# A change to a kernel

A Trainium2 kernel in raw Bass. Each change is traced through the code before it is run; then its result is given, and at the end why.

## The inputs

From the reference program:

~~~python
D_MODEL = 1024
BATCH = 1
SEQ = 512
DEPTH = 1
HEAD_DIM = 64
RWKV_HEADS = 16
RWKV_DIM = RWKV_HEADS * HEAD_DIM
DECAY_LORA = 64
AAA_LORA = 64
GATE_LORA = 160
GN_EPS = HEAD_DIM * 1e-5
RWKV_IN = 3 * RWKV_DIM + DECAY_LORA + AAA_LORA + GATE_LORA
DIL_GROUPS = ((128, 1), (512, 4), (2048, 16))
HEADS_PER_GROUP = 4
ATTN_HEADS = 3 * HEADS_PER_GROUP
ATTN_DIM = ATTN_HEADS * HEAD_DIM
ATTN_OUT_DIM = HEADS_PER_GROUP * HEAD_DIM
IN_SPLITS = (RWKV_DIM, RWKV_DIM, RWKV_DIM, DECAY_LORA, AAA_LORA, GATE_LORA,
             ATTN_DIM, ATTN_DIM, ATTN_DIM, D_MODEL, D_MODEL)
N_IN = RWKV_IN + 3 * ATTN_DIM + 2 * D_MODEL
MEM_LEN = 256
XATTN_HEADS = 4
XATTN_HEAD_DIM = D_MODEL // XATTN_HEADS
FFN_DIM = 4 * D_MODEL
NORM_EPS = 1e-6
DEPTH_2 = 2
F_WIDTH = D_MODEL
F_GROUP_DIM = 128
F_GROUPS = F_WIDTH // F_GROUP_DIM
RET_HEADS = 4
RET_DK = D_MODEL // RET_HEADS
RET_DV = D_MODEL // RET_HEADS
RET_QK = RET_HEADS * RET_DK
RET_V = RET_HEADS * RET_DV
CHUNK = 128
N_MOD = 6
def setup_inputs(seed=0):
    out = dict(first_inputs(seed))
    for name, value in second_inputs(seed + 1).items():
        if name != "x":
            out[name + "_2"] = value
    return out
def setup_inputs(seed=0):
    import zlib
    import numpy as np
    out = dict(_drawn_inputs(seed))
    spreads = {}
    factors = {'norm_mix_g': 3.945,
     'w2': 3.452,
     'a0': 4.133,
     'k_k': 5.35,
     'k_a': 3.173,
     'gn_w': 8.0,
     'gn_b': 8.0,
     'norm_x_g': 8.0,
     'norm_mem_g': 8.0,
     'norm_ffn_g': 3.089,
     'norm1_g_2': 7.319,
     'norm2_g_2': 6.045,
     'conv_b_2': 6.457,
     'final_g_2': 2.843}
    for name, (base, spread) in spreads.items():
        noise = np.random.default_rng([zlib.crc32(name.encode()), seed]).standard_normal(out[name].shape)
        drawn = base * np.exp(spread * noise) if base else spread * noise
        out[name] = __import__('jax').numpy.asarray(drawn.astype(out[name].dtype))
    for name, factor in factors.items():
        out[name] = (out[name] * factor).astype(out[name].dtype)
    return out
~~~

## The kernel

This version passes the check below. Parts that the changes do not touch are left out, as marked.

~~~python
from contextlib import ExitStack
import numpy as np
import concourse.bass as bass
from concourse import mybir
P = 128
F32 = mybir.dt.float32
F32R = mybir.dt.float32r
ALU = mybir.AluOpType
ACT = mybir.ActivationFunctionType
AX_X = mybir.AxisListType.X
D = 1024
S = 512
M = 256
KT = D // P
TC = S // P
# ... lines 16 to 19 left out
XH = 4
# ... lines 21 to 25 left out
BANKS = 4
# ... lines 27 to 49 left out
class Plan:
    def __init__(self):
        self.tiles, self.stages, self.source, self.conv, self.splits = [], {}, [], [], {}
# ... lines 53 to 55 left out
    def plain(self, name, weight, layer, col, n, row=0, k=KT, src="A1"):
        start, per = len(self.tiles), UNIT // P
        for j in range(n):
            blocks = []
            for i in range(k):
                b = j * k + i
                if b % per == 0:
                    self.unit("blocks", weight, layer, row, col, k, b, min(per, n * k - b))
                blocks.append((len(self.source) - 1, P * (b % per), i))
            self.tiles.append(dict(blocks=blocks, src=src, rows=False))
        self.stages[name] = (start, len(self.tiles))
    def pairs(self, name, one, other, n):
        start = len(self.tiles)
        for j in range(n):
            for weight, layer, col, src in (one, other):
                u = self.unit("blocks", weight, layer, 0, col + P * j, KT, 0, KT)
                self.tiles.append(dict(blocks=[(u, P * i, i) for i in range(KT)], src=src, rows=False))
        self.stages[name] = (start, len(self.tiles))
    def token_major(self, name, weight, layer, col, cols, token_tiles, src="A1"):
        start = len(self.tiles)
        for c0 in range(0, cols, 512):
            w = min(512, cols - c0)
            per = UNIT // w
            us = [self.unit("rows", weight, layer, per * P * q, col + c0, w, per) for q in range(KT // per)]
            for t in range(token_tiles):
                self.tiles.append(dict(blocks=[(us[i // per], w * (i % per), i) for i in range(KT)], src=src,
                                       rows=True, width=w, token=t, col=c0))
        self.stages[name] = (start, len(self.tiles))
    def beside_attention(self, first, last):
        for t in range(self.stages[first][0], self.stages[last][1]):
            self.tiles[t]["bank"] = BANKS - 1
    def place(self):
        on, uses, nxt = {}, [0] * BANKS, 0
        for t, T in enumerate(self.tiles):
            b = T.setdefault("bank", nxt)
            nxt = (b + 1) % BANKS
            uses[b] += 1
            T["use"], T["previous"] = uses[b], on.get(b)
            on[b] = t
            T["on"] = dict(on)
    def split(self, name, buf, n, free_after, but=0):
        self.splits[name] = (len(self.conv), len(self.conv) + n)
        for j in range(n):
            self.conv.append((buf, j, self.stages[free_after][1] - but if free_after else 0))
def make_plan():
    p = Plan()
    p.split("n_mix", "A1", 8, None)
# ... lines 103 to 105 left out
    p.split("y_attn", "YA", 2, None)
# ... lines 107 to 110 left out
    p.split("y_rwkv", "A2", 8, None)
# ... lines 112 to 115 left out
    p.split("merged", "A1", 8, "gate_r")
    p.plain("mix_out", "w_out", 0, 0, 8)
    p.split("n_mem", "A2", 8, "rwkv_out")
    p.plain("mem_k", "xa_wkv", 0, 0, 8, src="A2")
    p.token_major("mem_v", "xa_wkv", 0, 1024, 1024, 2, src="A2")
    p.split("n_x", "A1", 8, "mix_out")
# ... lines 122 to 127 stand in the diff
        p.plain(f"up{c}", "ffn_w1", 0, P * a, n)
        p.split(f"hidden{c}", "A2", n, before)
        p.plain(f"down{c}", "ffn_w2", 0, 0, 8, row=P * a, k=n, src="A2")
        before = f"down{c}"
    for l in range(LAYERS):
        p.split(f"n1_{l}", "A1", 8, "up3" if l == 0 else "ff_in0_2")
        p.plain(f"fourier_in{l}", "w_in_2", l, 0, 8)
        p.split(f"fourier{l}", "A2", 8, before)
        p.pairs(f"fourier_out{l}", ("w_in_2", l, 5120, "A1"), ("w_fourier_2", l, 0, "A2"), 8)
        for h in range(XH):
# ... lines 138 to 141 left out
        p.split(f"ret{l}", "A2", 8, f"fourier_out{l}")
        p.pairs(f"ret_out{l}", ("w_in_2", l, 6144, "A1"), ("w_ret_2", l, 0, "A2"), 8)
        p.split(f"m{l}", "A1", 8, f"ret_out{l}", 1)
        p.plain(f"out{l}", "w_out_2", l, 0, 8)
        p.split(f"n2_{l}", "A1", 8, f"out{l}")
        before = f"ret_out{l}"
        for c, (a, n) in enumerate(chunks_of(FF2)):
            p.pairs(f"ff_in{l}_{c}", ("ffn_up_2", l, P * a, "A1"), ("ffn_up_2", l, P * (FF2 + a), "A1"), n)
            p.split(f"ff{l}_{c}", "A2", n, before)
# ... lines 151 to 156 left out
def build_program(nc, plan, ap, out):
    tiles, stages, conv, splits = plan.tiles, plan.stages, plan.conv, plan.splits
    n_units = len(plan.source)
    last_block = {}
    for t, T in enumerate(tiles):
        for i, (u, _, _) in enumerate(T["blocks"]):
            last_block[u] = (t, i)
    UNIT_FREE, within = {}, 0
    for u in sorted(last_block):
        t, i = last_block[u]
        if i == len(tiles[t]["blocks"]) - 1:
# ... lines 168 to 172 left out
    with ctx:
# ... lines 174 to 176 left out
        def sem(name):
            if name not in sems:
                sems[name] = ctx.enter_context(nc.semaphore(name))
            return sems[name]
# ... lines 181 to 196 left out
        banks = [ctx.enter_context(nc.psum_tensor(f"bank{i}", [P, 512], F32)) for i in range(8)]
        free_at = [0]
        def take(*shape):
            n = 1
            for x in shape:
                n *= x
            a = arena[:, free_at[0]:free_at[0] + n]
            free_at[0] += n
            assert free_at[0] <= ARENA, (free_at[0], ARENA)
            if len(shape) == 2:
                return a.rearrange("p (a b) -> p a b", b=shape[1])
            if len(shape) == 3:
                return a.rearrange("p (a b c) -> p a b c", b=shape[1], c=shape[2])
            return a
# ... lines 211 to 251 left out
        PT = take(1280)
# ... lines 253 to 256 left out
        YB = take(KT, S)
# ... lines 258 to 261 left out
        XQ = YB
        XP = take(TC, M)
        XPT = take(2, S)
        x_stat = take(TC, 4)
# ... lines 266 to 309 left out
            return tiles[t]["bank"]
        def evacuated(eng, t):
            eng.wait_ge(sem(f"bank_free{bank_of(t)}"), tiles[t]["use"])
        def all_evacuated(eng, stage):
            for t in tiles[stages[stage][1] - 1]["on"].values():
# ... lines 315 to 318 left out
        NOW = list(range(stages["qk1"][0], stages["v1"][1])), list(range(stages["lora"][0], stages["rkv0"][1]))
# ... lines 320 to 323 left out
        def slot_tiles(it, part):
            ts = NOW[0] + NOW[1]
# ... lines 326 to 329 left out
                for i, (u, _, _) in enumerate(tiles[t]["blocks"]):
# ... lines 331 to 392 left out
        for l in range(LAYERS):
            if l:
                REQUESTS += [(stages[f"ff_out{l - 1}_{len(chunks_of(FF2)) - 1}"][1] - 1, TC)]
            for hd in range(XH):
                before = f"ret_k{l}_{hd + 1}" if hd + 1 < XH else f"ret_g{l}_{hd}"
                REQUESTS += [(stages[before][1] - 1, TC)]
            REQUESTS += [(stages[f"out{l}"][1] - 1, TC)]
        REQUESTS += [(len(tiles) - 1, TC)]
        @block.sync
        def _(sp):
            first_up = min(u for u, _, _ in tiles[stages["up0"][0]]["blocks"])
# ... lines 404 to 419 left out
        def _(pool):
            done = [0]
            def low_weights(end):
                for u in range(done[0], min(end, n_units)):
# ... lines 424 to 427 left out
                    for c in range(0, UNIT, UNIT // 4):
                        cols = slice(c, c + UNIT // 4)
                        ins = nc.gpsimd.tensor_tensor(w_lo[:, k, cols], w_raw[:, k, cols], w_hi[:, k, cols].bitcast(F32),
                                                      ALU.subtract)
                    ins.then_inc(sem("w_low"), 1)
                done[0] = max(done[0], min(end, n_units))
            nc.gpsimd.memset(exponent[:], -0.5).then_inc(sem("exponent_set"), 1)
            pool.wait_ge(sem("exponent_set"), 1)
            for r, (t, cols) in enumerate(REQUESTS):
                low_weights(max(u for u, _, _ in tiles[t]["blocks"]) + 1 + AHEAD if t is not None else AHEAD)
                pool.wait_ge(sem("stats_ready"), r + 1)
                if r >= 2:
                    pool.wait_ge(sem("spread"), r - 1)
# ... lines 441 to 444 left out
        def _(pe):
            seen = {"low": 0, "weights": 0}
            def tile(t, first_conv, n=S, only=None):
                T = tiles[t]
                if T["previous"] is not None and not only:
                    evacuated(pe, T["previous"])
                src = acts[T["src"]]
                dst = banks[bank_of(t)]
                for i, (u, col, k) in enumerate(T["blocks"]):
                    if only is not None and i != only:
                        continue
                    if u + 1 > seen["weights"]:
                        pe.wait_ge(sem("w_low"), u + 1)
                        seen["weights"] = u + 1
                    if first_conv + k + 1 > seen["low"]:
                        pe.wait_ge(sem("low_done"), first_conv + k + 1)
                        seen["low"] = first_conv + k + 1
                    s = u % RING
                    first, last = i == 0, i == len(T["blocks"]) - 1
                    if T["rows"]:
                        w = T["width"]
                        xs = [src[:, q, k, T["token"] * P:(T["token"] + 1) * P] for q in range(2)]
                        wh, wl = w_hi[:, s, col:col + w], w_lo[:, s, col:col + w]
                        o = dst[:, 0:w]
                        nc.tensor.matmul(o, xs[0], wh, start=first, stop=False)
                        nc.tensor.matmul(o, xs[0], wl, start=False, stop=False)
                        mm = nc.tensor.matmul(o, xs[1], wh, start=False, stop=last)
                    else:
                        wh, wl = w_hi[:, s, col:col + P], w_lo[:, s, col:col + P]
                        xh, xl = src[:, 0, k, 0:n], src[:, 1, k, 0:n]
                        o = dst[:, 0:n]
                        nc.tensor.matmul(o, wh, xh, start=first, stop=False)
                        nc.tensor.matmul(o, wh, xl, start=False, stop=False)
                        mm = nc.tensor.matmul(o, wl, xh, start=False, stop=last)
                    if last_block[u] == (t, i) and not last:
                        mm.then_inc(sem("unit_used"), 1)
                if last:
                    mm.then_inc(sem("tile_done"), 1)
# ... lines 483 to 492 left out
            def sum_last(name, n=S):
                s = squares_before(name) + KT - 1
                pe.wait_ge(sem("sq_used"), s)
                pe.wait_ge(sem("stats_ready"), requests[0])
                for c in range(n // P):
                    cols = slice(c * P, (c + 1) * P)
                    nc.tensor.matmul(banks[5][:, c:c + 1], square_sum[:, cols], ones[:, 0:1], start=(c == 0), stop=False,
                                     skip_group_check=True)
                pe.wait_ge(sem("sq_ready"), s + 1)
                for c in range(n // P):
                    cols = slice(c * P, (c + 1) * P)
                    mm = nc.tensor.matmul(banks[5][:, c:c + 1], squares[:, s % 2, cols], ones[:, 0:1], start=False,
                                          stop=True, skip_group_check=True)
                mm.then_inc(sem("sq_used"), 1)
            def spread(bank, n=S, per=1, first=0, again=False):
                requests[0] += not again
                r = requests[0] - 1
                pe.wait_ge(sem("inverse_ready"), r + 1)
                for c in range(n // P):
                    for i in range(per):
                        w = P // per
                        at = first + per * c + i
                        mm = nc.tensor.matmul(bank[w * i:w * (i + 1), c * P:(c + 1) * P],
# ... lines 516 to 525 stand in the diff
                    tile(t, splits[split][0], n)
                if norm:
                    sum_last(norm)
                    spread(banks[4])
            def pair_stage(name, one, other, done=0):
                t0, t1 = stages[name]
                for t in range(t0 + done, t1):
                    tile(t, splits[(one, other)[(t - t0) % 2]][0])
            pe.wait_ge(sem("ld_table"), 16)
            for j in range(KT):
# ... lines 536 to 542 stand in the diff
            def scores(it):
                hh, c = it // TC, it % TC
                if it >= 1:
                    pe.wait_ge(sem("att_scored"), it)
                else:
                    pe.wait_ge(sem("low_done"), splits["n_mix"][1])
                if c == 0 and hh % 2 == 0:
                    for t in range(*stages[f"qk{hh // 2}"]):
                        evacuated(pe, t)
# ... lines 552 to 560 left out
            def turn(it):
# ... lines 562 to 564 left out
                for n, _ in enumerate(att_blocks(it)):
# ... lines 566 to 568 left out
            def weigh(it):
# ... lines 570 to 577 left out
                for n, (g, kc) in enumerate(bl):
# ... lines 579 to 582 left out
            for it in range(4 * TC + 1):
# ... lines 584 to 586 left out
                if it == 1:
                    all_evacuated(pe, "v0")
# ... lines 589 to 611 left out
            def side(name, p):
# ... lines 613 to 632 left out
                elif name in ("kb", "vb"):
                    spread(b, per=2)
# ... lines 635 to 643 left out
            n_mix = splits["n_mix"][0]
            tile(t0, n_mix)
# ... lines 646 to 648 left out
            tile(t0 + 1, n_mix)
            side("ks", 0)
            side("kb", 0)
            tile(t0 + 2, n_mix)
            side("bo", 0)
            for p in range(PAIRS):
                piece = [0]
                def pieces(n):
                    for _ in range(n):
                        if piece[0] < KT * len(beside(p)):
                            tile(beside(p)[piece[0] // KT], n_mix, only=piece[0] % KT)
# ... lines 660 to 769 left out
            t0, t1 = stages["attn_out"]
# ... lines 771 to 778 left out
            for t in range(t0 + 4, t1):
                tile(t, splits["y_attn"][0])
            stage("gate_r", "n_mix")
            stage("rwkv_out", "y_rwkv")
            for i, t in enumerate(range(*stages["mix_out"])):
                tile(t, splits["merged"][0])
                if i == 4:
                    sum_last("mem", M)
                    spread(banks[4], M)
            for t in range(*stages["mem_k"]):
# ... lines 789 to 820 stand in the diff
                for d in range(2):
                    for m in range(2):
# ... lines 823 to 829 stand in the diff
                    k = i % ADA
                    mm = nc.tensor.matmul(banks[6][:, i:i + 1], ADA_SUM[:, k * P:(k + 1) * P], ones[:, 0:1],
                                          start=True, stop=True)
                mm.then_inc(sem("ada_summed"), 1)
            for c, _ in enumerate(chunks_of(FF1)):
                for name, split in ((f"up{c}", "n_ffn"), (f"down{c}", f"hidden{c}")):
                    opened = 0
                    if name == "up0":
                        opened = 3
                        opening(name, split, opened)
                    for t in range(*stages[name]):
                        if t >= stages[name][0] + opened:
                            tile(t, splits[split][0])
                        i = t - stages["up0"][0] - 2
# ... lines 844 to 846 left out
            sum_last("final")
# ... lines 848 to 858 left out
            spread(banks[4], first=TC)
            spread(banks[7], again=True)
            for l in range(LAYERS):
# ... lines 862 to 909 left out
                for hd in range(XH):
                    n = XH * l + hd
# ... lines 912 to 920 left out
                    if hd + 1 < XH:
# ... lines 922 to 931 left out
                    if hd + 1 < XH:
# ... lines 933 to 937 left out
                    if hd + 1 < XH:
# ... lines 939 to 945 left out
                    if hd + 1 < XH:
# ... lines 947 to 949 left out
                    spread(banks[6])
                pair_stage(f"ret_out{l}", f"n1_{l}", f"ret{l}", 1)
                stage(f"out{l}", f"m{l}", norm=f"n2_{l}")
                for c, _ in enumerate(chunks_of(FF2)):
                    stage(f"ff_in{l}_{c}", f"n2_{l}", opened=0 if c else 3)
                    last = c == len(chunks_of(FF2)) - 1
                    after = "out" if l == LAYERS - 1 else f"n1_{l + 1}"
                    stage(f"ff_out{l}_{c}", f"ff{l}_{c}", norm=after if last else None)
        @block.scalar
        def _(act):
            ahead = [0]
            counts = {}
            def done(ins, signal, wait=False):
                counts[signal] = counts.get(signal, 0) + 1
                ins.then_inc(sem(signal), 1)
                if wait:
                    act.wait_ge(sem(signal), counts[signal])
            def follow(t):
                T = tiles[t]
                again = T["rows"] and tiles[t + 1]["blocks"][0][0] == T["blocks"][0][0]
                last = min(max(u for u, _, _ in T["blocks"]) + (0 if again else 2), n_units - 1)
                if t == len(tiles) - 1:
                    last = n_units - 1
                cast_to(last)
            def cast_to(last):
                while ahead[0] <= last:
                    u, k = ahead[0], ahead[0] % RING
                    act.wait_ge(sem(f"w_landed{k}"), 16 * (u // RING + 1))
                    if u >= RING:
                        unit_free(act, u - RING)
# ... lines 980 to 986 stand in the diff
                    sem(f"bank_free{bank_of(t)}"), 1)
            def high(q, shift=None, src=None):
                buf, j, free_after = conv[q]
                act.wait_ge(sem("tmp_ready"), q + 1)
                if free_after:
                    tile_done(act, free_after - 1)
                n = M if splits["n_mem"][0] <= q < splits["n_mem"][1] else S
# ... lines 994 to 999 stand in the diff
                for j, q in enumerate(range(*splits[split])):
                    high(q, None if shifts is None else shifts[:, j:j + 1])
            def square(name, j, src, n=S):
                s = squares_before(name) + j
                if s >= 2:
                    act.wait_ge(sem("sq_used"), s - 1)
# ... lines 1006 to 1014 left out
            cast_opening("qk0", 3)
            highs("n_mix")
            def take_operand(t):
                half = int(t >= stages["qk1"][0])
                j, T = t - stages[f"qk{half}"][0], tiles[t]
                if T["rows"]:
# ... lines 1021 to 1029 stand in the diff
            def to_raw(t, i):
                if i >= 2:
                    act.wait_ge(sem("shift_done"), i - 1)
                take_tile(t, RAW[:, i % 2, 8:8 + S])
            def take_slot(it, part):
                for t in slot_tiles(it, part):
                    if t < stages["lora"][0]:
                        take_operand(t)
                    else:
                        to_raw(t, t - stages["lora"][0])
                if slot_pieces(it, part):
                    cast_to(slot_units(it, part))
            q_attn = splits["y_attn"][0]
            def turned_out(it):
# ... lines 1044 to 1048 left out
                for i in range((nb + 3) // 4):
                    w = min(4, nb - 4 * i) * P
                    ins = nc.scalar.copy(PT[:, 512 * i:512 * i + w], banks[i][:, 0:w])
                done(ins, "att_turned")
            for it in range(4 * TC):
# ... lines 1054 to 1059 left out
                done(nc.scalar.activation(SC[:, it % 2, 0:nb * P], SC[:, it % 2, 0:nb * P], ACT.Exp,
                                          bias=att_stat[:, it % 2, 0:1], scale=1.0,
                                          accum_out=att_stat[:, it % 2, 1:2]), "att_exp")
                take_slot(it, 1)
                if it == 2 * TC + 2:
                    high(q_attn)
            follow(stages["rkv1"][0])
            act.wait_ge(sem("shift_done"), 3)
            done(nc.scalar.activation(LORA[0:64, :], LORA[0:64, :], ACT.Tanh), "lora_ready")
            turned_out(4 * TC - 1)
            for i in range(2):
                done(nc.scalar.activation(GD[:, i, :], GD[:, i, :], ACT.Sigmoid), "lora_ready")
            def raw(p, i):
                to_raw(stages[f"rkv{p}"][0] + i, 3 + 3 * p + i)
            def half_tanh(name, p, dst, bias):
                side_made(act, name, p)
                nc.scalar.activation(dst, banks[4][:], ACT.Tanh, bias=half_bias[:, bias + p:bias + p + 1],
                                     scale=0.5).then_inc(sem("side_emptied"), 1)
            def key_squares(p):
                act.wait_ge(sem("rw_kk"), p + 1)
                done(nc.scalar.activation(RK, KK, ACT.Square), "rw_kk_sq")
            def decays(p):
                act.wait_ge(sem("rw_cs"), p + 1)
                nc.scalar.activation(W, CS, ACT.Exp, scale=LOG_DECAY)
                nc.scalar.activation(WI, CS, ACT.Exp, scale=-LOG_DECAY)
                done(nc.scalar.activation(WX, WX, ACT.Exp, scale=LOG_DECAY), "rw_w")
# ... lines 1086 to 1091 left out
            def spread_a(p):
                act.wait_ge(sem("rw_a"), p + 1)
                for h in range(2):
                    r = slice(64 * h, 64 * h + 64)
                    ins = nc.scalar.copy(AXs[p % 2][r, :, 64 * h:64 * h + 64], ARs[p % 2][r, :, 0, :])
                done(ins, "rw_ax")
            half_tanh("zw", 0, SW, 0)
            half_tanh("za", 0, A_, 8)
            high(q_attn + 1)
            key_squares(0)
            follow(stages["rkv1"][0] + 1)
# ... lines 1103 to 1105 left out
            follow(stages["rkv1"][0] + 2)
            for p in range(PAIRS):
                BX, KX, VX = BXs[p % 2], KXs[p % 2], VXs[p % 2]
                more = p + 1 < PAIRS
                if not more:
                    for j, t in enumerate(beside(p - 1)):
                        take_tile(t, GATES[:, j, :], func=ACT.Sigmoid)
# ... lines 1113 to 1115 left out
                def halves(name, h, wide, compact):
# ... lines 1117 to 1119 left out
                    if wide is not None:
                        ins = nc.scalar.activation(wide[:, cs, :], src, ACT.Copy)
                    if compact is not None:
                        for i in range(2):
                            r = slice(64 * i, 64 * i + 64)
                            ins = nc.scalar.activation(compact[r, cs, :], src[r, :, 64 * i:64 * i + 64], ACT.Copy)
                    ins.then_inc(sem("rw_emptied_a"), 1)
# ... lines 1127 to 1130 left out
                if p:
                    act.wait_ge(sem("rw_yc"), p)
                    done(nc.scalar.activation(YSQ, YC, ACT.Square), "rw_ysq")
# ... lines 1134 to 1136 left out
                for l in range(1, 6):
# ... lines 1138 to 1151 left out
                    if l == 2:
# ... lines 1153 to 1155 left out
                        follow(nxt.pop(0))
                    elif l in (3, 4) and nxt:
                        follow(nxt.pop(0))
# ... lines 1159 to 1171 left out
                while nxt:
                    follow(nxt.pop(0))
                made(act, "Y", p)
                nc.scalar.activation(YK, rbank("Y", p)[:], ACT.Copy).then_inc(sem("rw_emptied_a"), 1)
            for j, t in enumerate(beside(PAIRS - 1)):
                take_tile(t, GATES[:, 4 + j, :], func=ACT.Sigmoid)
# ... lines 1178 to 1182 left out
            done(nc.scalar.activation(YSQ, YC, ACT.Square), "rw_ysq")
            for t in range(*stages["attn_out"]):
                follow(t)
            q = splits["y_rwkv"][0]
            for j, t in enumerate(range(*stages["gate_r"])):
                evacuated(act, stages["attn_out"][0] + j)
                take_tile(t, GATES[:, j, :], func=ACT.Sigmoid)
                high(q + j)
            act.dma_start(H, ap["x"]).then_inc(sem("ld_x"), 16)
            def gates(t_gates):
                for t in t_gates:
# ... lines 1194 to 1196 left out
                    follow(t)
# ... lines 1198 to 1201 left out
                    follow(t + 1)
            q = splits["merged"][0]
            for j, t in enumerate(range(*stages["rwkv_out"])):
                follow(t)
                if j:
                    high(q + j - 1)
            high(q + KT - 1)
            act.wait_ge(sem("ld_mem"), 16)
            q = splits["n_mem"][0]
            for i, t in enumerate(range(*stages["mix_out"])):
                follow(t)
                for j in range(2 * (i % 4), 2 * (i % 4) + 2):
                    if i < 4:
                        square("mem", j, MEM[:, j, :], M)
                    else:
                        high(q + j)
            for j, t in enumerate(range(*stages["mem_k"])):
                evacuated(act, stages["mix_out"][0] + j)
# ... lines 1220 to 1249 stand in the diff
            act.wait_ge(sem("ld_params"), 16)
            done(nc.scalar.activation(c_act, prm("c", 0, 8), ACT.Silu), "c_ready")
            for t in range(*stages["x_out"]):
# ... lines 1253 to 1260 stand in the diff
                for t in range(t0, t1):
                    i = 8 * c + t - t0
                    follow(t)
                    tile_done(act, t)
                    if t - t0 >= 2:
                        act.wait_ge(sem("tmp_ready"), q + t - t0 - 1)
                    nc.scalar.activation(RELU[:, i % 2, :], banks[bank_of(t)][:], ACT.Relu).then_inc(
                        sem(f"bank_free{bank_of(t)}"), 1)
                    if t > t0:
                        high(q + t - t0 - 1)
                high(q + t1 - t0 - 1)
                t0, t1 = stages[f"down{c}"]
                for t in range(t0, t1):
                    follow(t)
                    if c == 3:
                        evacuated(act, t)
# ... lines 1277 to 1280 left out
                        nc.scalar.activation(scaled_squares[:, j % 2, :], H[:, j, :], ACT.Square,
                                             scale=prm("g_final", j)).then_inc(sem("scaled_sq_ready"), 1)
            for l in range(LAYERS):
# ... lines 1284 to 1286 left out
                for j in range(KT + 2):
                    if j < KT:
                        if KT * l + j >= 2:
                            act.wait_ge(sem("f_folded"), KT * l + j - 1)
                        take_tile(t0 + j, UF[:, j % 2, :])
                    if 1 <= j <= KT:
# ... lines 1293 to 1296 left out
                        for i in range(2):
                            done(nc.scalar.copy(PF[:, (j - 1) % 2, 2 * i:2 * i + 2, :],
                                                banks[4 + i][:].rearrange("p (c f) -> p c f", f=256)), "f_half")
                    if j >= 2:
                        high(splits[f"fourier{l}"][0] + j - 2)
                gates(range(stages[f"fourier_out{l}"][0], stages[f"fourier_out{l}"][1], 2))
                def take_values(hd):
                    if XH * l + hd:
# ... lines 1305 to 1310 stand in the diff
                    for what in "qk":
                        for t in range(*stages[f"ret_{what}{l}_{hd}"]):
                            follow(t)
                    if hd == 0:
                        act.wait_ge(sem("gate_used"), counts["gate_ready"])
                        act.dma_start(COS, ap["rotary"][:, 0, :]).then_inc(sem("ret_tables"), 16)
# ... lines 1317 to 1322 left out
                    for t in range(*stages[f"ret_g{l}_{hd}"]):
# ... lines 1324 to 1326 left out
                        take_tile(t, RG[:, i, :], func=ACT.Silu)
                    if hd + 1 < XH:
                        for t in range(*stages[f"ret_q{l}_{hd + 1}"]):
                            follow(t)
                    for d in range(2):
                        act.wait_ge(sem("ret_y"), 2 * n + d + 1)
                        done(nc.scalar.copy(RY[:, d, :], banks[6 + d][:]), "ret_copied")
                    if hd + 1 < XH:
                        for t in range(*stages[f"ret_k{l}_{hd + 1}"]):
                            follow(t)
                    for d in range(2):
                        act.wait_ge(sem("ret_centred"), 2 * n + d + 1)
                        done(nc.scalar.activation(ROT[:, 2 + d, :], RY[:, d, :], ACT.Square), "ret_sq")
                    if hd + 1 < XH:
                        take_values(hd + 1)
                    else:
                        follow(stages[f"ret_out{l}"][0])
                    for d in range(2):
                        high(splits[f"ret{l}"][0] + 2 * hd + d)
                gates(range(stages[f"ret_out{l}"][0], stages[f"ret_out{l}"][1], 2))
                for j in range(KT):
                    high(splits[f"m{l}"][0] + j, src=MERGED[:, j, :])
                t0 = stages[f"out{l}"][0]
                for t in range(*stages[f"out{l}"]):
# ... lines 1351 to 1358 stand in the diff
                    for j in range(n):
                        i = FF2 * l + a + j
                        for half in range(2):
                            if 2 * i + half >= 2:
                                act.wait_ge(sem("conv_done"), 2 * i + half - 1)
                            take_tile(t0 + 2 * j + half, FRAW[:, half, 8:8 + S])
                        act.wait_ge(sem("conv_done"), 2 * i + 1)
                        done(nc.scalar.activation(CONV[:, i % 2, 0, :], CONV[:, i % 2, 0, :], ACT.Gelu), "gelu")
                        if j:
                            high(q + j - 1)
                    high(q + n - 1)
                    t0 = stages[f"ff_out{l}_{c}"][0]
                    for t in range(t0, t0 + 8):
                        follow(t)
                        if c == len(chunks_of(FF2)) - 1:
                            evacuated(act, t)
                            square("out" if l == LAYERS - 1 else f"n1_{l + 1}", t - t0, H[:, t - t0, :])
        @block.vector
        def _(dve):
            counts = {}
            V_ = nc.vector
            def do(ins, signal="vector_step", value=None):
                if value is None:
                    value = counts[signal] = counts.get(signal, 0) + 1
                ins.then_inc(sem(signal), 1)
                dve.wait_ge(sem(signal), value)
            def take_tile(t, make_op):
                tile_done(dve, t)
                do(make_op(banks[bank_of(t)]), f"bank_free{bank_of(t)}", tiles[t]["use"])
            def low(q, shift=None, src=None):
                buf, j, _ = conv[q]
                n = M if splits["n_mem"][0] <= q < splits["n_mem"][1] else S
# ... lines 1391 to 1397 left out
            def split_all(split, make_op, shifts=None):
                q0, q1 = splits[split]
# ... lines 1400 to 1404 left out
            def statistic(src, count, cols, eps):
                r = counts.get("stats_ready", 0)
                if r >= 2:
                    dve.wait_ge(sem("spread"), r - 1)
                if eps is None:
                    do(V_.tensor_scalar(rsqrt(r)[:, 0:cols], src, count, None, ALU.max), "stats_ready")
                else:
                    do(V_.tensor_scalar(rsqrt(r)[:, 0:cols], src, 1.0 / count, eps, ALU.mult, ALU.add), "stats_ready")
            def spread_out():
                dve.wait_ge(sem("spread"), counts["stats_ready"])
# ... lines 1415 to 1426 left out
            def add_to_h(t, j, scale=None):
                if scale is None:
                    take_tile(t, lambda b: V_.tensor_tensor(H[:, j, :], H[:, j, :], b[:], ALU.add))
                else:
                    take_tile(t, lambda b: V_.scalar_tensor_tensor(H[:, j, :], b[:], scale, H[:, j, :], ALU.mult,
# ... lines 1432 to 1436 left out
            split_all("n_mix", lambda j, d: scaled_by(d, H[:, j, :], prm("g_mix", j), "tmp_ready"))
# ... lines 1438 to 1441 left out
            def shift(t, i, mu, dst):
                evacuated(dve, t)
# ... lines 1444 to 1458 left out
            def weights(it):
# ... lines 1460 to 1462 left out
                do(V_.reciprocal(st[:, 2:3], st[:, 1:2]))
# ... lines 1464 to 1515 left out
            def key_statistic(p):
                side_made(dve, "ks", p)
                r = counts.get("stats_ready", 0)
                if r >= 2:
                    dve.wait_ge(sem("spread"), r - 1)
# ... lines 1521 to 1578 left out
            for p in range(PAIRS):
# ... lines 1580 to 1651 left out
                def expand(dst, src, h, signal="vector_step"):
# ... lines 1653 to 1674 left out
            def attention_out(j0, j1):
                for j in range(j0, j1):
                    evacuated(dve, stages["gate_a"][0] + j)
                    take_tile(t_attn + j, lambda b: V_.tensor_tensor(MERGED[:, j, :], GATES[:, j, :], b[:], ALU.mult))
# ... lines 1679 to 1695 left out
            def gated_pairs(name, first, j0=0, j1=KT):
                t0 = stages[name][0]
                for j in range(j0, j1):
                    g = gate()
                    evacuated(dve, t0 + 2 * j)
                    dst = MERGED[:, j, :] if first else g
                    take_tile(t0 + 2 * j + 1, lambda b: V_.tensor_tensor(dst, g, b[:], ALU.mult))
# ... lines 1703 to 1708 left out
            for j, t in enumerate(range(*stages["rwkv_out"])):
                evacuated(dve, stages["gate_r"][0] + j)
                take_tile(t, lambda b: V_.tensor_tensor(GATES[:, j, :], GATES[:, j, :], b[:], ALU.mult))
# ... lines 1712 to 1716 left out
            for i in range(KT):
                if i == 4:
                    inverse_deviation("mem", M)
                for j in (range(2 * (i - 4), 2 * (i - 4) + 2) if i >= 4 else ()):
                    q = splits["n_mem"][0] + j
                    scaled_by(tmp[:, q % 2, 0:M], MEM[:, j, :], prm("g_mem", j), "tmp_ready", M)
                    if j % 2:
                        low(q - 1)
                        low(q)
                add_to_h(stages["mix_out"][0] + i, i)
                for j in (range(2 * i, 2 * i + 2) if i < 4 else ()):
                    add_squares("mem", j, M)
            for j in range(KT - 1):
                add_squares("x", j)
# ... lines 1731 to 1743 stand in the diff
                for d in range(2):
                    q = splits["x_o"][0] + 2 * hd + d
                    do(V_.tensor_copy(tmp[:, q % 2, :], banks[6 + d][:]), "tmp_ready")
                for d in range(2):
                    low(splits["x_o"][0] + 2 * hd + d)
            for j in range(KT):
                add_squares("ffn", j - 1)
                add_to_h(stages["x_out"][0] + j, j)
            do(V_.memset(spare, 0.0), "x_done")
            inverse_deviation("ffn")
# ... lines 1754 to 1766 left out
            for c, _ in enumerate(chunks_of(FF1)):
                t0 = stages[f"up{c}"][0]
                def squared(j, d):
                    evacuated(dve, t0 + j)
# ... lines 1771 to 1774 left out
                for j in range(KT):
# ... lines 1776 to 1784 left out
                    if 16 * c + 8 + j == ADA_SPAN + 3:
                        dve.wait_ge(sem("ada_summed"), 2 * ADA // KT)
                        for l in range(LAYERS):
                            do(V_.tensor_tensor(mods[:, ADA * l:ADA * (l + 1)], banks[6][:, ADA * l:ADA * (l + 1)],
                                                prm(f"ada_b{l}", 0, ADA), ALU.add))
                            for i in range(2):
                                do(V_.scalar_tensor_tensor(scaled[:, 16 * l + 8 * i:16 * l + 8 * i + 8],
                                                           mods[:, ADA * l + 24 * i + 8:ADA * l + 24 * i + 16], 1.0,
                                                           prm(f"norm{i + 1}_{l}", 0, 8), ALU.add, ALU.mult))
# ... lines 1794 to 1796 left out
            dve.wait_ge(sem("spread"), r - 1)
            one, two = rsqrt(r)[:, 0:TC], rsqrt(r)[:, TC:2 * TC]
            do(V_.tensor_scalar(one, banks[5][:, 0:TC], 1.0 / D, EPS, ALU.mult, ALU.add))
            do(V_.reciprocal(two, one))
# ... lines 1801 to 1805 left out
            for l in range(LAYERS):
# ... lines 1807 to 1825 left out
                def fold(j):
                    g = KT * l + j
                    evacuated(dve, stages[f"fourier_in{l}"][0] + j)
# ... lines 1829 to 1850 left out
                def rotate(hd, what, dst):
# ... lines 1852 to 1857 left out
                    take_tile(t0, lambda b: V_.tensor_tensor(ROT[:, 0, :], b[:], SIN, ALU.mult))
                    take_tile(t0 + 1, lambda b: V_.tensor_tensor(ROT[:, 1, :], b[:], COS, ALU.mult))
# ... lines 1860 to 2035 left out
~~~

## The check

Each version is built for the chip and then run in the instruction-level simulator with its race detector on. The run must end, and the outputs must be finite and agree with the reference within bounds. A version can fail by a data race, a semaphore race, a deadlock, NaN or inf, wrong values, a read of memory that it has not written, or a refusal by the build. The simulator fills memory that was never written with NaN and refuses most reads of bytes that still belong to an earlier tile.

## Change 1, to the kernel above

~~~diff
--- before.py
+++ after.py
@@ -122,6 +122,8 @@
     p.plain("x_q", "xa_wq", 0, 0, 8)
     p.split("x_o", "A2", 8, "mem_v")
     p.plain("x_out", "xa_wo", 0, 0, 8, src="A2")
+    for j, t in enumerate(range(p.stages["x_q"][0], p.stages["x_out"][0] + 1)):
+        p.tiles[t]["bank"] = 2 + j % 2
     p.split("n_ffn", "A1", 8, "x_q")
     before = "x_out"
     for c, (a, n) in enumerate(chunks_of(FF1)):
@@ -516,10 +518,12 @@
                                               rsqrt(r)[:, at:at + 1].to_broadcast([P, w]), ident,
                                               start=True, stop=True)
                 mm.then_inc(sem("spread_again" if again else "spread"), 1)
+            def together(ts, split):
+                for k in range(KT):
+                    for t in ts:
+                        tile(t, splits[split][0], only=k)
             def opening(name, split, count):
-                for k in range(KT):
-                    for t in range(stages[name][0], stages[name][0] + count):
-                        tile(t, splits[split][0], only=k)
+                together(range(stages[name][0], stages[name][0] + count), split)
             def stage(name, split, n=S, norm=None, opened=0):
                 opening(name, split, opened)
                 for t in range(stages[name][0] + opened, stages[name][1]):
@@ -536,7 +540,7 @@
                 sum_squares("mix", j)
             spread(banks[4])
             stage("qk0", "n_mix", opened=3)
-            stage("v0", "n_mix")
+            together(range(*stages["v0"]), "n_mix")
             def slot(it, part):
                 for n in slot_pieces(it, part):
                     tile((NOW[0] + NOW[1])[n // KT], splits["n_mix"][0], only=n % KT)
@@ -789,32 +793,42 @@
                 tile(t, splits["n_mem"][0], M)
             sum_last("x")
             spread(banks[4])
-            stage("mem_v", "n_mem")
-            def x_queries(hd):
-                for d in range(2):
-                    tile(stages["x_q"][0] + 2 * hd + d, splits["n_x"][0])
+            for t in range(*stages["mem_v"], 2):
+                together((t, t + 1), "n_mem")
+            def x_query(j):
+                tile(stages["x_q"][0] + j, splits["n_x"][0])
+            x_out = stages["x_out"][0]
+            def x_out_blocks(j, blocks):
+                for k in blocks:
+                    tile(x_out + j, splits["x_o"][0], only=k)
             opening("x_q", "n_x", 2)
             for hd in range(XH):
-                evacuated(pe, stages["x_q"][0] + 2 * hd + 1)
+                for d in range(2):
+                    evacuated(pe, stages["x_q"][0] + 2 * hd + d)
                 if hd == 0:
                     all_evacuated(pe, "mem_v")
                 else:
-                    pe.wait_ge(sem("x_scored"), hd)
+                    pe.wait_ge(sem("x_scored"), TC * hd)
                 for c in range(TC):
                     for k in range(2):
                         mm = nc.tensor.matmul(banks[4 + c // 2][:, M * (c % 2):M * (c % 2 + 1)],
                                               XQ[:, 2 * hd + k, c * P:(c + 1) * P], KM[:, 2 * hd + k, :],
                                               start=(k == 0), stop=(k == 1))
-                mm.then_inc(sem("x_raw"), 1)
+                    if c % 2:
+                        mm.then_inc(sem("x_raw"), 1)
                 if hd + 1 < XH:
-                    x_queries(hd + 1)
-                    for t in tiles[stages["x_q"][0] + 2 * hd + 3]["on"].values():
-                        evacuated(pe, t)
+                    x_query(2 * hd + 2)
+                else:
+                    x_out_blocks(0, range(6))
                 pe.wait_ge(sem("x_p"), hd + 1)
                 for m in range(2):
                     for c in range(TC):
                         mm = nc.tensor.transpose(banks[m][:, c * P:(c + 1) * P], XP[:, c, m * P:(m + 1) * P], ident)
                 mm.then_inc(sem("x_t"), 1)
+                if hd + 1 < XH:
+                    x_query(2 * hd + 3)
+                else:
+                    x_out_blocks(1, range(6))
                 pe.wait_ge(sem("x_turned"), hd + 1)
                 if hd:
                     pe.wait_ge(sem("tmp_ready"), splits["x_o"][0] + 2 * hd)
@@ -823,7 +837,13 @@
                         mm = nc.tensor.matmul(banks[6 + d][:], VM[:, m, 256 * hd + P * d:256 * hd + P * (d + 1)],
                                               XPT[:, m, :], start=(m == 0), stop=(m == 1))
                 mm.then_inc(sem("x_y"), 1)
-            stage("x_out", "x_o", norm="ffn")
+            x_out_blocks(2, range(6))
+            for j in range(3):
+                x_out_blocks(j, range(6, KT))
+            for t in range(x_out + 3, stages["x_out"][1]):
+                tile(t, splits["x_o"][0])
+            sum_last("ffn")
+            spread(banks[4])
             def modulation(b):
                 pe.wait_ge(sem("ada_used"), KT * (b + 1))
                 for i in range(KT * b, KT * (b + 1)):
@@ -980,7 +1000,7 @@
                     nc.scalar.copy(w_hi[:, k, :], w_raw[:, k, :]).then_inc(sem("w_high"), 1)
                     ahead[0] += 1
             def take_tile(t, dst, n=S, func=ACT.Copy, scale=1.0, b0=0):
-                if t not in NOW[0] and t not in NOW[1]:
+                if t not in NOW[0] and t not in NOW[1] and not tiles[t]["rows"]:
                     follow(t)
                 tile_done(act, t)
                 nc.scalar.activation(dst, banks[bank_of(t)][:, 0:n], func, scale=scale).then_inc(
@@ -994,6 +1014,11 @@
                 o, x = acts[buf][:, 0, j, 0:n], tmp[:, q % 2, 0:n] if src is None else src
                 ins = nc.scalar.copy(o, x) if shift is None else nc.scalar.activation(o, x, ACT.Identity, bias=shift)
                 ins.then_inc(sem("high_done"), 1)
+            def take_together(ts, take, ahead):
+                us = sorted({u for t in ts for u, _, _ in tiles[t]["blocks"]})
+                cast_to(us[-1] + ahead)
+                for t in ts:
+                    take(t)
             def cast_opening(name, count):
                 cast_to(max(u for t in range(stages[name][0], stages[name][0] + count) for u, _, _ in tiles[t]["blocks"]))
             def highs(split, shifts=None):
@@ -1021,9 +1046,10 @@
                     take_tile(t, VT[:, T["token"], 384 * half:384 * half + 384], 384)
                 else:
                     take_tile(t, QK[:, 6 * half + j, :], scale=0.125 if j < 3 else 1.0)
-            for t in range(stages["qk0"][0], stages["v0"][1]):
+            cast_opening("qk0", 5)
+            for t in range(*stages["qk0"]):
                 take_operand(t)
-            cast_to(tiles[NOW[0][0]]["blocks"][0][0] + 2)
+            take_together(range(*stages["v0"]), take_operand, 3)
             act.wait_ge(sem("rw_zeroed"), 1)
             act.dma_start(LW_DA, ap["lora_w"][0, :, 0, :]).then_inc(sem("lw_landed"), 16)
             act.dma_start(LW_G, ap["lora_w"][0, :, 1:3, :]).then_inc(sem("lw_g_landed"), 16)
@@ -1220,30 +1246,38 @@
                 square("x", j, H[:, j, :])
                 take_tile(t, KM[:, j, :], M)
             q = splits["n_x"][0]
-            for i, t in enumerate(range(*stages["mem_v"])):
+            def take_memory(t):
                 T = tiles[t]
-                follow(t)
-                high(q + 2 * i)
-                high(q + 2 * i + 1)
                 take_tile(t, VM[:, T["token"], T["col"]:T["col"] + T["width"]], T["width"])
-            def x_queries(hd):
-                for j in range(2 * hd, 2 * hd + 2):
-                    take_tile(stages["x_q"][0] + j, XQ[:, j, :], scale=1.0 / 16)
-            x_queries(0)
+            t0, t1 = stages["mem_v"]
+            cast_to(tiles[t0]["blocks"][-1][0])
+            for j in range(KT // 2):
+                high(q + j)
+            take_together((t0, t0 + 1), take_memory, 3)
+            for j in range(KT // 2, KT):
+                high(q + j)
+            take_together((t0 + 2, t0 + 3), take_memory, 3)
+            def x_query(j):
+                take_tile(stages["x_q"][0] + j, XQ[:, j, :], scale=1.0 / 16)
+            x_query(0)
+            x_query(1)
             for hd in range(XH):
-                act.wait_ge(sem("x_max"), hd + 1)
                 for c in range(TC):
-                    ins = nc.scalar.activation(XP[:, c, :], banks[4 + c // 2][:, M * (c % 2):M * (c % 2 + 1)], ACT.Exp,
-                                               bias=x_stat[:, c, 0:1], scale=1.0, accum_out=x_stat[:, c, 1:2])
-                done(ins, "x_scored")
+                    act.wait_ge(sem("x_max"), TC * hd + c - c % 2 + 2)
+                    done(nc.scalar.activation(XP[:, c, :], banks[4 + c // 2][:, M * (c % 2):M * (c % 2 + 1)], ACT.Exp,
+                                              bias=x_stat[:, c, 0:1], scale=1.0, accum_out=x_stat[:, c, 1:2]), "x_scored")
                 if hd + 1 < XH:
-                    x_queries(hd + 1)
+                    x_query(2 * hd + 2)
+                else:
+                    cast_opening("x_out", 4)
                 act.wait_ge(sem("x_t"), hd + 1)
                 if hd:
                     act.wait_ge(sem("x_y"), hd)
                 for m in range(2):
                     ins = nc.scalar.copy(XPT[:, m, :], banks[m][:])
                 done(ins, "x_turned")
+                if hd + 1 < XH:
+                    x_query(2 * hd + 3)
                 for d in range(2):
                     high(splits["x_o"][0] + 2 * hd + d)
             t0 = stages["x_out"][0]
@@ -1253,8 +1287,9 @@
                 follow(t)
                 evacuated(act, t)
                 square("ffn", t - t0, H[:, t - t0, :])
-            cast_opening("up0", 3)
+            cast_opening("up0", 4)
             highs("n_ffn")
+            cast_opening("up0", 5)
             for c, _ in enumerate(chunks_of(FF1)):
                 q = splits[f"hidden{c}"][0]
                 t0, t1 = stages[f"up{c}"]
@@ -1305,6 +1340,7 @@
                         act.wait_ge(sem("ret_y"), 2 * (XH * l + hd))
                     t0 = stages[f"ret_v{l}_{hd}"][0]
                     for t in range(t0, t0 + TC):
+                        follow(t)
                         take_tile(t, RV[:, t - t0, :], 256)
                 for hd in range(XH):
                     n = XH * l + hd
@@ -1351,8 +1387,9 @@
                     follow(t)
                     evacuated(act, t)
                     square(f"n2_{l}", t - t0, H[:, t - t0, :])
-                cast_opening(f"ff_in{l}_0", 3)
+                cast_opening(f"ff_in{l}_0", 4)
                 highs(f"n2_{l}", shifts_of(l, 1))
+                cast_opening(f"ff_in{l}_0", 5)
                 for c, (a, n) in enumerate(chunks_of(FF2)):
                     t0 = stages[f"ff_in{l}_{c}"][0]
                     q = splits[f"ff{l}_{c}"][0]
@@ -1731,13 +1768,13 @@
             inverse_deviation("x")
             split_all("n_x", lambda j, d: scaled_by(d, H[:, j, :], prm("g_x", j), "tmp_ready"))
             for hd in range(XH):
-                dve.wait_ge(sem("x_raw"), hd + 1)
                 for c in range(TC):
+                    dve.wait_ge(sem("x_raw"), 2 * hd + c // 2 + 1)
                     do(V_.tensor_reduce(x_stat[:, c, 0:1], banks[4 + c // 2][:, M * (c % 2):M * (c % 2 + 1)], AX_X,
-                                        ALU.max, negate=True), "x_max" if c == TC - 1 else "vector_step")
-                dve.wait_ge(sem("x_scored"), hd + 1)
-                do(V_.reciprocal(x_stat[:, :, 2:3], x_stat[:, :, 1:2]))
+                                        ALU.max, negate=True), "x_max")
                 for c in range(TC):
+                    dve.wait_ge(sem("x_scored"), TC * hd + c + 1)
+                    do(V_.reciprocal(x_stat[:, c, 2:3], x_stat[:, c, 1:2]))
                     do(V_.tensor_scalar(XP[:, c, :], XP[:, c, :], x_stat[:, c, 2:3], None, ALU.mult),
                        "x_p" if c == TC - 1 else "vector_step")
                 dve.wait_ge(sem("x_y"), hd + 1)
~~~

### Trace

1. Hunks in order.
 - Plan: the eight `x_q` tiles and the first `x_out` tile get banks 2, 3, 2, … 2.
 - PE: `together` is factored out of `opening`, and `v0` now runs k-outer over its tiles.
 - PE cross attention: `mem_v` runs in pairs. Each head's two next queries are split around the transposes. `x_raw` is raised twice per head, and `x_scored` is compared with `TC * hd`. The first three `x_out` tiles start early in pieces.
 - ACT: `take_tile` no longer follows for row tiles, and `take_together` is added. The `v0`, `mem_v`, query, exp and `x_out` casting orders change, as do the `up0`/`ff_in` opening casts. `take_values` gains `follow(t)`.
 - DVE: waits become per bank on `x_raw` and per chunk on `x_scored`. `x_max` rises four times per head, and the reciprocal becomes [P,1].

2. Banks. `place` uses `T.setdefault("bank", nxt)`, then `nxt = (b + 1) % BANKS`. The splits add no tiles, so `x_q` 0..7 take 2,3,2,3,2,3,2,3 and `x_out` 0 takes 2. `x_out` 1, 2, 3, 4 then take 3, 0, 1, 2. Banks 0 and 1 are therefore free of projection tiles during all four heads, which suits the transposes into `banks[m]`. Later tiles may rotate differently from before. The printed uses go through `bank_of`, `use`, `previous` and `on`, which `place` recomputes. Retention code with fixed banks is partly left out.

3. `together` and `tile`. The guard is `T["previous"] is not None and not only`; with `only=0`, `not only` is true, so the first block of each tile waits for its bank. For `v0`, four tiles sit in four banks after six `qk0` tiles, and ACT empties all of `qk0` before `v0`. Each bank has one open group, so `start=first` in one clears nothing in another; the Trainium skill's PSUM page puts the zero region inside one bank. Last blocks come out in tile order, so `tile_done` still counts in order. For a shared unit, `last_block[u]` is the last tile's block, which k-outer order also issues last, before the next unit's blocks. `unit_used` therefore rises in unit order.

4. Does casting deadlock? RING and UNIT are left out. The `pairs` columns `P * i` for eight blocks put UNIT at 1024 or more. With 1024, a 512-wide row tile needs four units, and the old `follow` cast all four before the first tile ended, so RING must be at least 4. The trial uses RING 4.
 `cast_opening("qk0", 5)` needs `qk0` 0 finished. It stands after `highs("n_mix")`, and PE needs nothing further from ACT for that tile. `take_together(v0, …, 3)` reaches the last unit plus 3, which reuses `v0`'s third unit. PE releases that unit at k=5 without waiting for any `v0` evacuation. The end point equals the removed `blocks[0][0] + 2` if `qk1` follows `v0` directly.

5. `mem_v`. `cast_to(tiles[t0]["blocks"][-1][0])` casts on to unit 3, over `mem_k` units already consumed. Four `high` calls for `n_x` follow. They need `tmp_ready`, which follows the spread that PE issues before `mem_v`. The first pair then casts 4..6, needing 0..2, which PE frees using the `n_mem` operands alone. The second pair casts the eighth `mem_v` unit, needing the fourth, and `x_q` 0..2, needing 4..6. `follow` for query 1 casts `x_q` 3, needing the eighth `mem_v` unit, finished by then. All eight highs are issued in ascending order. DVE may stall in the `n_x` split meanwhile, but nothing PE does for the first `mem_v` pair needs it.

6. Scores and their banks. At hd 0 PE waits for `x_q` 0 and 1 separately, which is required because they now count on different semaphores, and for all `mem_v` evacuations, covering VM and banks 0 and 1. Chunks 0,1 fill bank 4 and raise `x_raw` to 1; chunks 2,3 fill bank 5 and raise it to 2. DVE waits `2 * hd + c // 2 + 1`: 1,1,2,2 at hd 0 and 7,7,8,8 at hd 3. It therefore reads bank 4 only when PE has moved to bank 5.
 Can ACT and DVE meet in one bank, which the Trainium skill's PSUM page calls a collision even for two reads? ACT waits `TC * hd + c - c % 2 + 2`: 2,2,4,4 at hd 0 and 14,14,16,16 at hd 3. Both reductions of a bank are then complete. PE's next head waits `x_scored` at `TC * hd`, after every exp.

7. Small buffers. `x_stat` column 0 is rewritten by DVE only after it waited all four `x_scored` of the previous head. Column 1 is rewritten by ACT after `x_t`, which follows `x_p`, hence after the reciprocals. XP is rewritten after the same `x_t`. XPT is rewritten after `x_y` at hd. The reciprocal's result is ordered before its use by `do`, which waits on its own increment.

8. Query order, head 0. PE issues query 2 (bank 2, `x_q` 0 emptied), waits `x_p`, transposes, issues query 3, waits `x_turned`. ACT does the exps, takes query 2, waits `x_t`, copies banks 0 and 1, raises `x_turned`, takes query 3, then the highs. Neither side waits on something the other issues later. Head 2 follows the same pattern for queries 6 and 7; ACT's follows cast `x_out` 0 and 1, needing `x_q` 4 and 5 done.

9. Head 3, the early `x_out`. `x_out_blocks(0, range(6))` needs `low_done` through `x_o` index 5, from head 2. ACT issues high 4 and 5 at the end of head 2, and DVE's lows follow before its wait for head 3. PE has issued head 3's scores first, and DVE does not need `x_out` for them. `cast_opening("x_out", 4)` needs `x_q` 6 and 7 consumed, which they are.
 Does the pool stop short of these units? It walks units in order, and the statistics after `x` belong to `ffn`, which follows `x_out`. The exact request line is left out.
 Bank 2 waits on `x_q` 6 and bank 3 on `x_q` 7. `x_out` 2 goes to bank 0 after the loop, past `x_turned` 4, so ACT's copy is over. Blocks 6 and 7 then close tiles 0,1,2 in order, and later tiles wait for evacuation normally. `sum_last("ffn")` and `spread(banks[4])` equal the removed stage's tail.

10. Row tiles without follow: `v0` and `mem_v` are cast by `take_together`, `v1` is in NOW, and `ret_v` has the explicit `follow(t)`. No printed row tile is lost.

11. Opening casts. `cast_opening("up0", 4)` needs `x_out` 7 consumed, true after the squares; 5 comes after `highs("n_ffn")` and needs `up0` 0, which PE can finish. The `ff_in` pair is alike, over `out` tiles. Could the weight DMA of the fourth `up0` unit wait on the modulation work? The sync queue's lines around `first_up` are left out, so this remains unproven but unsupported by any printed line.

12. Weighing. No printed line leads to a fault. The riskiest new access is ACT's exp of bank 4 beside DVE's reductions, closed by `TC * hd + c - c % 2 + 2`. The remaining doubt is the hidden ring size and DMA order. The forecast is that the version should pass.

Verdict before the run: it passes the check (chance of passing: 85 in 100).

### Result

The version passed the check. It also gave the right result on a Trainium2 chip.

## Why change 1 passed

A near version failed with a data race:

~~~text
PsumBankConflict: PSUM bank conflict (core 0): DVE READ(bank4) and the earlier Activation READ(bank4) both use PSUM bank 4, partitions 0-31, and nothing orders them: the earlier instruction is Activation instruction #681 and engine DVE is only synchronized with Activation instructions through #680.
Prior Instruction I-22790 : ACT Activation wait:S[x_max]>=1 out=[dt.float32@arena_set+9216:[[21000, 128], [1, 256]], dt.float32@arena_set+11265:[[21000, 128], [1, 1]]] in=[dt.float32@bank4_set:[[512, 128], [1, 256]], dt.float32@arena_set+11264:[[21000, 128], [1, 1]], 1, 0] func=ActivationFunctionType.Exp  update:S[x_scored]++1
[cut]
~~~

From that version to this one:

~~~diff
--- before.py
+++ after.py
@@ -1264,5 +1264,5 @@
             for hd in range(XH):
                 for c in range(TC):
-                    act.wait_ge(sem("x_max"), TC * hd + c + 1)
+                    act.wait_ge(sem("x_max"), TC * hd + c - c % 2 + 2)
                     done(nc.scalar.activation(XP[:, c, :], banks[4 + c // 2][:, M * (c % 2):M * (c % 2 + 1)], ACT.Exp,
                                               bias=x_stat[:, c, 0:1], scale=1.0, accum_out=x_stat[:, c, 1:2]), "x_scored")
~~~

The place most easily broken is PSUM bank 4 (or 5), where two chunks of scores share one bank: `banks[4 + c // 2]`. ACT's exp and DVE's `V_.tensor_reduce` both read it. Splitting the old whole-head waits into per-chunk ones lets them overlap.

In the near version ACT waited `TC * hd + c + 1`. At head 0 chunk 0 that is 1, so the exp started once DVE had reduced chunk 0, while DVE went on to reduce chunk 1 from the same bank. The message names an Activation read of bank4 waiting `S[x_max]>=1`, and a DVE read of bank4 synchronized only through Activation instruction #680, while the exp is #681. The DVE instruction is not printed; it is likely the chunk 1 reduction.

The passing line waits `TC * hd + c - c % 2 + 2`, that is 2, 2, 4, 4 at head 0. Both reductions of a bank are complete before any exp reads it. DVE returns to that bank only for the next head, after the `x_raw` increments that PE raises behind `pe.wait_ge(sem("x_scored"), TC * hd)`.

The rule comes from the message and the Trainium skill's PSUM page: two engines may not use one bank and quadrant at once, reads against reads included. The page says the collision is a hardware error, with wrong data for the readers. The near version on a chip: not run.

The trace in hindsight. The forecast was right, by the real cause. Step 6 decided it: it computed waits 2,2,4,4 and 14,14,16,16 and asked whether ACT and DVE can meet in one bank. One side remark there is false: the separate waits are said to be "required because they now count on different semaphores". Adjacent queries already sat in different banks under `nxt = (b + 1) % BANKS`, so "now" is wrong. "Required" is unsupported too: at head 0 the unchanged kernel, which passes, waited only for the second query, and ACT empties that one after the first.

Steps 4 and 5 assumed a ring of 4 with `UNIT` of 1024; steps 9 and 11 left the request line and the sync queue's lines open. The pass shows that none of these stops or corrupts the run; it does not show the ring size.

To carry over. When a wait for a whole group is split into waits per chunk, check which chunks share a PSUM bank: the consumer on another engine must wait for every access of the first engine to that bank and quadrant that does not itself wait for the consumer, even where both only read different columns.
